# A change to a kernel

A Trainium2 kernel in raw Bass. Each change is traced through the code before it is run; then its result is given, and at the end why.

## The inputs

From the reference program:

~~~python
D_MODEL = 1024
BATCH = 1
SEQ = 1024
DEPTH = 2
DEC_BATCH = 8
DEC_SEQ = 4
PAST_LEN = 256
PAGE_SIZE = 128
N_A_LAYERS = DEPTH // 2
N_B_LAYERS = DEPTH - N_A_LAYERS
SGU_CHUNK = 128
SGU_GROUPS = 8
SGU_GROUP_DIM = D_MODEL // SGU_GROUPS
N_HEADS = 16
HEAD_DIM = D_MODEL // N_HEADS
SB_BLOCK = 128
SB_BIAS_INIT = -8.0
D_FF = ((8 * D_MODEL // 3 + 255) // 256) * 256
NORM_EPS = 1e-6
kernel_name = 'yoco_sgu_stickbreaking_decode_step'
_drawn_inputs = setup_inputs
def setup_inputs(seed: int = 0) -> dict:
    key = jax.random.key(seed)
    ks = jax.random.split(key, 24)
    n_pages = PAST_LEN // PAGE_SIZE
    n_used = DEC_BATCH * n_pages
    n_phys = (n_used * 5) // 4
    def w(k, shape, fan_in):
        return jax.random.normal(k, shape, jnp.float32) * (fan_in ** -0.5)
    def gain(k, shape):
        return 1.0 + 0.02 * jax.random.normal(k, shape, jnp.float32)
    perm = jax.random.permutation(ks[4], n_phys)[:n_used]
    page_table = perm.reshape(DEC_BATCH, n_pages).astype(jnp.int32)
    return {
        'x_prompt': jax.random.normal(ks[0], (BATCH, SEQ, D_MODEL), jnp.float32),
        'x_sample': jax.random.normal(ks[1], (DEC_BATCH, DEC_SEQ, D_MODEL), jnp.float32),
        'cache_k': jax.random.normal(ks[2], (n_phys, PAGE_SIZE, N_HEADS, HEAD_DIM), jnp.float32),
        'cache_v': jax.random.normal(ks[3], (n_phys, PAGE_SIZE, N_HEADS, HEAD_DIM), jnp.float32),
        'page_table': page_table,
        'norm_mix_g': gain(ks[5], (DEPTH, D_MODEL)),
        'a_w_in': w(ks[6], (N_A_LAYERS, D_MODEL, 2 * D_MODEL), D_MODEL),
        'a_v_g': gain(ks[7], (N_A_LAYERS, D_MODEL)),
        'a_ws': w(ks[8], (N_A_LAYERS, SGU_GROUPS, SGU_CHUNK, SGU_CHUNK), SGU_CHUNK),
        'a_bs': 1.0 + 0.02 * jax.random.normal(ks[9], (N_A_LAYERS, SGU_GROUPS, SGU_CHUNK), jnp.float32),
        'a_w_out': w(ks[10], (N_A_LAYERS, D_MODEL, D_MODEL), D_MODEL),
        'kv_norm_g': gain(ks[11], (D_MODEL,)),
        'w_k': w(ks[12], (D_MODEL, D_MODEL), D_MODEL),
        'w_v': w(ks[13], (D_MODEL, D_MODEL), D_MODEL),
        'b_w_q': w(ks[14], (N_B_LAYERS, D_MODEL, D_MODEL), D_MODEL),
        'b_sb_bias': SB_BIAS_INIT + 0.1 * jax.random.normal(ks[21], (N_B_LAYERS, N_HEADS), jnp.float32),
        'b_w_o': w(ks[15], (N_B_LAYERS, D_MODEL, D_MODEL), D_MODEL),
        'norm_ffn_g': gain(ks[16], (DEPTH, D_MODEL)),
        'w_gate': w(ks[17], (DEPTH, D_MODEL, D_FF), D_MODEL),
        'w_up': w(ks[18], (DEPTH, D_MODEL, D_FF), D_MODEL),
        'w_down': w(ks[19], (DEPTH, D_FF, D_MODEL), D_FF),
        'norm_final_g': gain(ks[20], (D_MODEL,)),
    }
def setup_inputs(seed=0):
    import zlib
    import numpy as np
    out = dict(_drawn_inputs(seed))
    spreads = {}
    factors = {'cache_k': 6.479,
     'cache_v': 5.131,
     'a_v_g': 8.328,
     'a_bs': 4.701,
     'kv_norm_g': 7.724,
     'b_w_q': 4.004,
     'b_sb_bias': 8.0,
     'norm_ffn_g': 3.193,
     'norm_final_g': 8.565}
    for name, (base, spread) in spreads.items():
        noise = np.random.default_rng([zlib.crc32(name.encode()), seed]).standard_normal(out[name].shape)
        drawn = base * np.exp(spread * noise) if base else spread * noise
        out[name] = __import__('jax').numpy.asarray(drawn.astype(out[name].dtype))
    for name, factor in factors.items():
        out[name] = (out[name] * factor).astype(out[name].dtype)
    return out
~~~

## The kernel

This version passes the check below. Parts that the changes do not touch are left out, as marked.

~~~python
from contextlib import ExitStack
import concourse.bass as bass
from concourse import mybir
P = 128
F32 = mybir.dt.float32
F32R = mybir.dt.float32r
BF16 = mybir.dt.bfloat16
I32 = mybir.dt.int32
ALU = mybir.AluOpType
ACT = mybir.ActivationFunctionType
D = 1024
KT = D // P
SEQ = 1024
DB, DL = 8, 4
RS = DB * DL
R = SEQ + RS
RT = SEQ // P
NC = 3
CH = R // NC
HEADS, HD = 16, 64
PAIRS = HEADS // 2
DFF = 2816
FT = DFF // P
FG = FT // 2
# ... lines 25 to 27 left out
TB = 512
# ... lines 29 to 31 left out
Q_FFN = [24, 24 + 6 * FG]
Q_END = Q_FFN[1] + 6 * FG
R_O = 3 * PAIRS
HALF = D // 2
JOBS = ([(R_O + n // 2, n % 2) for n in range(12)] + [(n // 2, n % 2) for n in range(2 * R_O)]
# ... lines 37 to 44 left out
T_WOUT = T_SGU + 3 * KT
T_FFN = [T_WOUT + KT, 0]
T_KQV = T_FFN[0] + 4 * FG + 8 * FG
T_O = T_KQV + 2
T_FFN[1] = T_O + KT
# ... lines 50 to 52 left out
X_NORM = [3 + 2 * RT + 1]
X_NORM.append(X_NORM[0] + NC)
X_VT = X_NORM[1] + NC
X_NORM.append(X_VT + 3 * KT)
X_NORM.append(X_NORM[2] + NC)
X_KV = X_NORM[3] + NC
# ... lines 59 to 65 stand in the diff
    s = 11 + 2 * g if g < 6 else 16 + g
    return u, s
def freed_by():
    f = {}
    for n in range(KT):
        f[Q_SGU + n] = T_SGU + n + 1
        f[Q_SGU + KT + n] = T_SGU + tile_of_gate(n)[0] + 1
        f[Q_WOUT + n] = T_WOUT + n + 1
    for q0, t0 in zip(Q_FFN, T_FFN):
        for n in range(4):
            f[q0 + n] = t0 + n + 1
# ... lines 77 to 89 left out
CW, CS = (384, 384, 288), (0, 384, 768)
CP = (384, 384, 256)
V_CHUNKS = (2, 1, 0)
V_PARTS = ((6, 8), (3, 6), (0, 3))
X_ORDER = [("c", 0), ("p", 0), ("v", 2), ("c", 1), ("p", 1), ("v", 1), ("c", 2), ("v", 0), ("p", 2), ("c", 3),
           ("k", 0), ("c", 4), ("p", 3), ("k", 1), ("c", 5), ("k", 2), ("c", 6), ("c", 7), ("c", 8)]
X_LAST = [("c", 0), ("p", 0), ("v", 2), ("c", 1), ("v", 1), ("p", 1), ("c", 2), ("p", 2), ("p", 3), ("v", 0),
          ("u", 0), ("u", 1), ("u", 2), ("u", 3), ("u", 4), ("u", 5), ("u", 6), ("u", 7), ("u", 8)]
AUX_ORDER = [x for x in X_ORDER if x[0] in "kpv"]
AUX_LAST = [x for x in X_LAST if x[0] in "kpv"]
NA = len(AUX_ORDER)
def aux_at(p, item, more=True):
    order = AUX_ORDER if more else AUX_LAST
    return X_ATT + NA * p + order.index(item)
U_TILES = (2, 1, 0)
# ... lines 105 to 111 stand in the diff
        return (p, c, s - lag) if s - lag < NS else None
    return (p - 1, 1 - c, s - lag + NS) if not isinstance(p, int) or p > 0 else None
def yoco_step(nc, x_prompt, x_sample, cache_k, cache_v, page_table, norm_mix_g, a_w_in, a_v_g, a_ws, a_bs, a_w_out,
              kv_norm_g, w_k, w_v, b_w_q, b_sb_bias, b_w_o, norm_ffn_g, w_gate, w_up, w_down, norm_final_g,
              y_prompt, y_sample, k_prompt, v_prompt, k_sample, v_sample, sgu_v):
    ds = bass.ds
    n_phys = cache_k.shape[0]
    with ExitStack() as ctx:
        def sb(name, shape, dt=F32, where=ctx):
            return where.enter_context(nc.sbuf_tensor(name, shape, dt))
        def sem(name):
            return ctx.enter_context(nc.semaphore(name))
# ... lines 124 to 132 left out
        scratch = sb("scratch", [P, R])
# ... lines 134 to 138 left out
        ident = sb("ident", [P, P])
        ident_b = sb("ident_b", [P, P], BF16)
        mask_b = sb("mask_b", [P, P], BF16)
        neg_ones = sb("neg_ones", [P, P])
# ... lines 143 to 145 left out
        gains = sb("gains", [P, 7 * KT])
        ones_col = sb("ones_col", [P, KT])
        eps = sb("eps", [P, 1])
        head_bias = sb("head_bias", [P, HEADS])
        pair_bias = sb("pair_bias", [P, 2, 2])
        r_col = sb("r_col", [P, RT + 1])
# ... lines 152 to 195 left out
        with ExitStack() as att:
# ... lines 197 to 204 left out
            k_page_t = sb("k_page_t", [P, 2, PG, P], where=att)
            v_page = sb("v_page", [P, DB * PAGES, P], where=att)
# ... lines 207 to 209 left out
        zb_flat = zb[:].rearrange("p n e t -> p (n e t)")
        k_first, q_first = zb_flat[:, 0:R], zb_flat[:, R:2 * R]
        k_row_first = sp[:].rearrange("p n e t -> p (n e t)")[:, 0:(RT + 1) * P].rearrange("p (c m) -> p c m", m=P)
        o_t = scratch
        with ExitStack() as ffn1:
            near_again = sb("near_again", [P, 2, KT, R], where=ffn1)
# ... lines 216 to 223 stand in the diff
        kept_lo = nc.dram_tensor("kept_lo", (NJ // 2, P, D), F32, kind="Internal").ap()
        ys_row = r_row[0:RS, 0:D]
        ps = ctx.enter_context(nc.psum_tensor("ps", [P, 6, TB], F32))
        aux = ctx.enter_context(nc.psum_tensor("aux", [P, 2, TB], F32))
        const_in = sem("const_in")
        gain_in = sem("gain_in")
# ... lines 230 to 235 left out
        w_ready = sem("w_ready")
# ... lines 237 to 242 left out
        tile_done = sem("tile_done")
        tile_out = sem("tile_out")
        aux_done = sem("aux_done")
        aux_out = sem("aux_out")
# ... lines 247 to 250 left out
        sq_added = sem("sq_added")
        r_done = sem("r_done")
# ... lines 253 to 265 left out
        hid_ready = sem("hid_ready")
# ... lines 267 to 306 left out
        s_m = sem("s_m")
        s_l = sem("s_l")
        s_spd = sem("s_spd")
        s_c = sem("s_c")
        s_ad = sem("s_ad")
        s_pv = sem("s_pv")
# ... lines 313 to 320 stand in the diff
        def chunks(ap):
            return ap.rearrange("p (c j) -> p c j", c=NC)
        def slot(q):
            for q0, tiles in zip(Q_FFN, FFN_TILES):
                if q0 <= q < q0 + 6 * FG and (q - q0) % 4 >= 2:
                    return tiles[0][:, (q - q0) % 2], tiles[1][:, (q - q0) % 2]
            n = (q + (q >= Q_FFN[1])) % 2
            return w_hi[:, n], w_lo[:, n]
# ... lines 329 to 342 left out
        ys2 = y_sample.rearrange("b l d -> (b l) d")
# ... lines 344 to 347 left out
        def _(sync):
# ... lines 349 to 353 left out
            def load(q, src, par):
                if not isinstance(q, int) or q >= 2:
                    sync.wait_ge(w_ready, q - 1)
                dst = w_raw[:, par, :]
                if len(src.shape) == 3:
                    dst = dst.rearrange("p (k m) -> p k m", k=KT)
# ... lines 360 to 396 left out
            def store_part(j, i=0):
                at, half = j // 2 + 6 * i, j % 2
                sync.wait_ge(pre_ready, j + 12 * i + 1)
                for kept, part in ((kept_hi, pre_hi), (kept_lo, pre_lo)):
                    dst = kept[ds(at, 1)].rearrange("o p d -> (o p) d")
                    sync.dma_start(dst[:, half * HALF:half * HALF + HALF], as32(part[:])).then_inc(pre_out, 16)
            def load_part(j, i=0):
                r, half = JOBS[j]
# ... lines 405 to 426 left out
            def slab(r, slot_r, par, used, value):
# ... lines 428 to 512 left out
            sync.wait_ge(unit_done, 3 * NC)
            for n in (1, 2):
                for dst, kept in ((w_hi, kept_hi), (w_lo, kept_lo)):
                    src = kept[ds(kept_at(R_O + n), 1)].rearrange("o p d -> (o p) d")[:, U_K * P:]
                    at, w = (KT - U_K) * (n - 1) * P, (KT - U_K) * P
                    sync.dma_start(as32(dst[:, 0, at:at + w]), src).then_inc(slab_in[0], 16)
            for n in range(4, KT):
                slab(R_O + n, R_O + n + 1, (n + 1) % 2, tile_done, T_O + (1 if n == 4 else n - 1))
            for n in range(2, 4):
                ffn_load(1, n)
            for i in range(0, (FG - 1) // 2):
                for c in range(12):
# ... lines 525 to 533 stand in the diff
            gp = nc.gpsimd
            gp.memset(ident[:], 0.0)
            gp.memset(neg_ones[:], -1.0)
            gp.memset(neg_tri[:], -1.0)
            gp.memset(scratch[:, 0:P], 0.0)
            gp.memset(eps[:], EPS)
            gp.memset(ones_col[:], 1.0)
            gp.memset(r_col[:], 0.0)
# ... lines 542 to 553 left out
            gp.tensor_copy(mask_b[:], scratch[:, 0:P]).then_inc(pool_const, 1)
            def split(q, step, i, par, gain, scaled, ring=2, used=tile_done):
                at = q + step * i
                half = at // 2 if isinstance(at, int) else q // 2 + (step // 2) * i
                pool.wait_ge(raw_in[par], 16 * (half + 1))
# ... lines 559 to 563 left out
                hi, lo = (x.rearrange("p (k m) -> p k m", k=KT) for x in slot(q))
                if gain is None:
                    one = ones_col[:].unsqueeze(2).to_broadcast([P, KT, P])
                    gp.tensor_tensor(hi, raw, one, ALU.mult).then_inc(w_hi_done, 1)
# ... lines 568 to 574 left out
            scaled = 0
# ... lines 576 to 579 left out
            for n in range(2):
                pool.wait_ge(aux_out, X_WS + n + 1)
                part = ws_t[:, 4 * n:4 * n + 4, :]
# ... lines 583 to 596 left out
            def job(j, i=0):
                r, at = JOBS[j][0], j + 12 * i
# ... lines 599 to 602 left out
                raw, hi, lo = (x[:].rearrange("p (k m) -> p k m", k=KT // 2) for x in (pre_raw, pre_hi, pre_lo))
# ... lines 604 to 615 left out
            q0 = Q_FFN[0]
# ... lines 617 to 650 left out
        def _(pe):
            mm = nc.tensor.matmul
            def bank_free(t):
                if not isinstance(t, int) or t >= 2:
                    pe.wait_ge(tile_out, t - 1)
# ... lines 656 to 673 left out
            def aux_free(x):
                if not isinstance(x, int) or x >= 2:
                    pe.wait_ge(aux_out, x - 1)
            def row_sums(event):
                pe.wait_ge(sq_added, KT * event)
                for c in range(NC):
                    x = X_NORM[event] + c
                    aux_free(x)
                    mm(aux[:, x % 2, 0:CH], neg_ones[:], scratch[:, c * CH:c * CH + CH],
                       start=True, stop=True).then_inc(aux_done, 1)
            def to_rows(src, x, par):
                for rnd in range(3):
                    aux_free(x + rnd)
                    bank = aux[:, (par + rnd) % 2, :]
                    if rnd < 2:
                        for c in range(4):
                            at = (4 * rnd + c) * P
                            last = nc.tensor.transpose(bank[:, c * P:c * P + P], src[:, at:at + P], ident[:])
                    else:
                        last = nc.tensor.transpose(bank[0:RS, 0:P], src[:, SEQ:R], ident[:])
                    last.then_inc(aux_done, 1)
# ... lines 695 to 697 left out
            for r in range(RT):
                pe.wait_ge(x_in_s[r], 16)
                for n in range(2):
                    x = X_ROWS + 2 * r + n
                    aux_free(x)
                    for c in range(4):
                        at = (4 * n + c) * P
# ... lines 705 to 741 left out
            def spatial(g, par, t, tpar):
                pe.wait_ge(aux_out, X_VT + 3 * g + 3)
# ... lines 744 to 749 left out
                mm(out[:, SEQ:R], sgu_row[0:RS, par, RT, :], w32.rearrange("p o t -> p (o t)"),
                   start=True, stop=True).then_inc(tile_done, 1)
# ... lines 752 to 763 left out
            spatial(6, 0, 22, 0)
            spatial(7, 1, 23, 1)
            def projections(t0, q0, first_input, source):
                project(t0, 0, q0, q0, first_input, source)
                project(t0 + 1, 1, q0 + 1, q0 + 1, source=source)
                for i in range(1, KT // 2):
# ... lines 770 to 782 stand in the diff
                        bank_free(t + n)
                        out = ps[:, 3 * (n % 2):3 * (n % 2) + 3, :]
                        ns = slice(n * P, n * P + P)
                        for f in range(2):
                            hi, lo = slot(slab + f)
                            for m, (w, x) in enumerate(((hi, hid_hi), (hi, hid_lo), (lo, hid_hi))):
                                for c in range(NC):
# ... lines 790 to 797 stand in the diff
                    project(t0 + n, n % 2, q0 + n, q0 + n, source=source)
                for i in range(0, (FG - 1) // 2):
                    for c in range(2):
                        for n in range(4):
# ... lines 802 to 808 stand in the diff
            zs = aux[:, 1, 0:3 * SC]
            o_rows = aux[:, 1, 2 * P:4 * P].rearrange("p (h d) -> p h d", h=2)
            o_turned = aux[:, 1, 0:2 * P].rearrange("p (h r) -> p h r", h=2)
            def scores(p, c, s):
                b, j, c0 = STEPS[s]
                if s == 0:
# ... lines 815 to 818 left out
                for m, (kn, qn) in enumerate(((K_HI, Q_HI), (K_HI, Q_LO), (K_LO, Q_HI))):
                    for e in range(2):
                        rows = slice(HD * e, HD * e + HD)
# ... lines 822 to 871 left out
            def sample_scores(p, c, rnd):
                pe.wait_ge(aux_out, aux_at(p, ("p", rnd), not isinstance(p, int) or p < PAIRS - 1) + 1)
                for i in range(PG):
                    b, j = divmod(PG * rnd + i, PAGES)
                    at = j * SC + b * 2 * DL
# ... lines 877 to 883 left out
            def x_turn(p, c, item, more):
                order = X_ORDER if more else X_LAST
                at = order.index(item)
# ... lines 887 to 897 left out
                if kind == "c":
# ... lines 899 to 905 left out
                    hi, lo = slab_slot(r_of)
                    cols = slice(CS[chunk], CS[chunk] + CW[chunk])
# ... lines 908 to 1143 left out
            pe.wait_ge(aux_out, X_NORM[4])
            pe.wait_ge(unit_out, NC * len(U_TILES))
            for i, n in enumerate(O_ORDER):
# ... lines 1147 to 1155 left out
                hi, lo = w_hi[:, slot_n], w_lo[:, slot_n]
                first_k = U_K if n in U_TILES else 0
                for k in range(first_k, KT):
                    if i == 0:
                        pe.wait_ge(in_ready, 32 + k + 1)
                    at = k if n not in (1, 2) else (KT - U_K) * (n - 1) + k - U_K
                    ks = slice(at * P, at * P + P)
                    for m, (w, x) in enumerate(((hi, in_hi), (hi, in_lo), (lo, in_hi))):
                        for c in range(NC):
                            last = mm(out[:, c, 0:CH], w[:, ks], x[:, k, c * CH:c * CH + CH],
# ... lines 1166 to 1179 stand in the diff
            def squares(k, src, buf, src_sem, value):
                act.wait_ge(src_sem, value)
                if not isinstance(k, int) or k >= 2:
                    act.wait_ge(sq_added, k - 1)
                fn(buf, src, ACT.Square).then_inc(sq_done, 1)
            def rms(event):
                for c in range(NC):
                    x = X_NORM[event] + c
                    act.wait_ge(aux_done, x + 1)
                    fn(scratch[:, c * CH:c * CH + CH], aux[:, x % 2, 0:CH], ACT.Sqrt, bias=eps[:, 0:1],
                       scale=-1.0 / D).then_inc(aux_out, 1)
            def rows_out(x, par, dst):
                for rnd in range(3):
                    act.wait_ge(aux_done, x + rnd + 1)
                    bank = aux[:, (par + rnd) % 2, :]
                    if rnd < 2:
                        nc.scalar.copy(dst[:, 4 * rnd:4 * rnd + 4, :],
                                       bank.rearrange("p (c m) -> p c m", c=4)).then_inc(aux_out, 1)
                    else:
                        nc.scalar.copy(dst[0:RS, RT, :], bank[0:RS, 0:P]).then_inc(aux_out, 1)
            def high(src, slot_k, dst=in_hi, gain=None):
                if gain is None:
                    nc.scalar.copy(dst[:, slot_k, :], src).then_inc(hi_done, 1)
                else:
                    col = KT * gain + slot_k
                    nc.scalar.mul(dst[:, slot_k, :], src, gains[:, col:col + 1]).then_inc(hi_done, 1)
            act.wait_ge(aux_done, 1)
            nc.scalar.copy(gains[:], aux[:, 0, 0:7 * KT]).then_inc(aux_out, 1)
            for r in range(RT):
# ... lines 1209 to 1211 left out
                fn(load_sq[:, r % 2, 0:D], x_in[:, r, :], ACT.Square, accum_out=r_col[:, r:r + 1]).then_inc(x_sq, 1)
# ... lines 1213 to 1233 left out
            def gelu_u(g, par, t):
# ... lines 1235 to 1237 left out
                fn(u_t[:, par, :], ev[:, par, :], ACT.Gelu).then_inc(u_act, 1)
# ... lines 1239 to 1241 left out
            def v_rows_out(g, par, turn, done_t):
                if done_t is not None:
                    act.wait_ge(tile_done, done_t)
                    act.wait_ge(sgu_out[par], 16 * turn)
                rows_out(X_VT + 3 * g, (X_VT + 3 * par) % 2, sgu_row[:, par])
                act.wait_ge(aux_out, X_VT + 3 * g + 3)
                act.dma_start(sgu2[:, ds(g * P, P)], sgu_row[0:RS, par, RT, :]).then_inc(sgu_out[par], 16)
# ... lines 1249 to 1258 left out
            for g in range(KT):
                act.wait_ge(y_ready, g + 1)
                if g == 0:
                    act.wait_ge(tile_done, tile_of_gate(KT - 1)[0] + 1)
                high(v_all[:, g, :], g, near_hi)
            def residual(t0, k0, buf, last_t, gain=None, dst=in_hi, order=range(KT)):
                act.wait_ge(tile_done, last_t)
                for i, n in enumerate(order):
                    squares(k0 + i, h[:, n, :], buf(i), tile_out, t0 + i + 1)
                    high(h[:, n, :], n, dst, gain)
            for n in range(2):
# ... lines 1270 to 1285 stand in the diff
                rms(event)
                def hidden(t, f, buf, ff, free_t):
                    act.wait_ge(tile_out, t + 1)
                    fn(gate[:, ff, :], gate[:, ff, :], ACT.Silu).then_inc(silu_done, 1)
                    act.wait_ge(prod_done, FT * layer + f + 1)
                    if free_t is not None:
                        act.wait_ge(tile_done, free_t)
                    nc.scalar.copy(hid_hi[:, buf, ff, :], up[:, ff, :]).then_inc(hid_hi_done, 1)
                for ff in range(2):
                    hidden(t0 + 2 * ff, ff, 0, ff, None)
                for ff in range(2):
                    hidden(t0 + 4 + 2 * ff, 2 + ff, 1, ff, None)
                for i in range(0, (FG - 3) // 2):
                    for c in range(2):
                        for ff in range(2):
                            hidden(t0 + 16 + 24 * i + 12 * c + 2 * ff, 4 + 4 * i + 2 * c + ff, c, ff,
                                   t0 + 16 + 24 * i + 12 * c)
                t = t0 + 4 + 12 * (FG - 2)
                for ff in range(2):
                    hidden(t + 2 * ff, FT - 2 + ff, 0, ff, t)
# ... lines 1306 to 1316 stand in the diff
            zs = aux[:, 1, 0:3 * SC]
            def biased(p, c, s):
                b, j, c0 = STEPS[s]
                act.wait_ge(z_done, NS * p + s + 1)
                if s >= 3 or not isinstance(p, int) or p > 0:
                    act.wait_ge(a_split, NS * p + s - 2)
                for e in range(2):
                    last = fn(zb[:, s % 3, e, c0:TB], ps[:, e, c0:TB], ACT.Identity, bias=pair_bias[:, c, e:e + 1],
                              scale=HD ** -0.5)
                last.then_inc(zb_done, 1)
            def weights(p, c, s):
# ... lines 1328 to 1333 left out
                fn(z, z, ACT.Exp).then_inc(a_done, 1)
            def exp_part(p, c, s):
# ... lines 1336 to 1338 left out
                fn(z, z, ACT.Exp).then_inc(e_done, 1)
            def log_part(p, c, s):
# ... lines 1341 to 1343 left out
                fn(z, z, ACT.Ln, bias=1.0).then_inc(l_done, 1)
            def rows_copied(bank, rnd, dst, x):
                act.wait_ge(aux_done, x + 1)
                if rnd < 2:
                    nc.scalar.copy(dst, bank[:, 0:3 * P].rearrange("p (c m) -> p c m", c=3)).then_inc(aux_out, 1)
# ... lines 1349 to 1394 left out
            def crossed(p, b):
# ... lines 1396 to 1400 left out
                cols = slice(TB * b, TB * b + TB)
# ... lines 1402 to 1576 left out
            def split_first(t, n, src):
                act.wait_ge(tile_out, T_KQV + t + 1)
                nc.scalar.copy(kq[:, 0, n, :], src[:, 0:SEQ]).then_inc(kq_hi, 3)
# ... lines 1580 to 1583 left out
            act.wait_ge(aux_out, X_KV + 3)
# ... lines 1585 to 1590 left out
                pair(p, p % 2)
            last_pair(PAIRS - 1, 1)
            act.wait_ge(o_out, 2 * PAIRS)
            act.wait_ge(s_out, PAIRS)
            high(o_t[:], KT - 1)
            act.wait_ge(k_out, 32 + 64 * (PAIRS - 1))
# ... lines 1597 to 1614 stand in the diff
            def low(k, src, slot_k, hi=in_hi, lo=in_lo, gain=None):
                dve.wait_ge(hi_done, k + 1)
                if gain is None:
                    vec.tensor_tensor(lo[:, slot_k, :], src, as32(hi[:, slot_k, :]), ALU.subtract)\
                        .then_inc(in_ready, 1)
                else:
                    col = KT * gain + slot_k
                    vec.scalar_tensor_tensor(lo[:, slot_k, :], src, gains[:, col:col + 1], as32(hi[:, slot_k, :]),
                                             ALU.mult, ALU.subtract).then_inc(in_ready, 1)
            def add_squares(k, buf, first):
                dve.wait_ge(sq_done, k + 1)
                if first:
                    vec.tensor_copy(scratch[:], buf).then_inc(sq_added, 1)
                else:
                    dve.wait_ge(sq_added, k)
                    vec.tensor_tensor(scratch[:], scratch[:], buf, ALU.add).then_inc(sq_added, 1)
            def row_scale(event, dst):
                dve.wait_ge(aux_out, X_NORM[event] + NC)
                vec.reciprocal(dst[:], scratch[:]).then_inc(r_done, 1)
                dve.wait_ge(r_done, event + 1)
            def scaled_out(t, par, dst):
                dve.wait_ge(tile_done, t + 1)
                vec.tensor_tensor(chunks(dst), ps[:, 3 * par:3 * par + 3, 0:CH], chunks(r_row[:]), ALU.mult)\
                    .then_inc(tile_out, 1)
            dve.wait_ge(pool_const, 3)
            dve.wait_ge(aux_out, 1)
            for r in range(RT):
                for n in range(2):
                    x = X_ROWS + 2 * r + n
                    dve.wait_ge(aux_done, x + 1)
                    vec.tensor_copy(h[:, 4 * n:4 * n + 4, r * P:r * P + P],
                                    aux[:, x % 2, :].rearrange("p (c m) -> p c m", c=4)).then_inc(aux_out, 1)
# ... lines 1647 to 1668 left out
            for g in range(KT):
                vec.scalar_tensor_tensor(v_all[:, g, :], v_all[:, g, :], gains[:, KT * G_V + g:KT * G_V + g + 1],
                                         r_v[:], ALU.mult, ALU.mult).then_inc(v_normed, 1)
            scaled_out(9, 1, ev[:, 1, :])
            dve.wait_ge(const_in, 32)
            def gated(g, par, t, tpar):
                dve.wait_ge(tile_done, t + 1)
# ... lines 1676 to 1678 left out
                vec.tensor_tensor(vg[:, 0:SEQ].rearrange("p (c t) -> p c t", t=P),
                                  s[:, 0:SEQ].rearrange("p (c t) -> p c t", t=P),
                                  bg.to_broadcast([P, RT, P]), ALU.add).then_inc(s_added, 1)
                vec.tensor_tensor(vg[:, SEQ:R].rearrange("p (b t) -> p b t", t=DL),
                                  s[:, SEQ:R].rearrange("p (b t) -> p b t", t=DL),
                                  bg[:, :, 0:DL].to_broadcast([P, DB, DL]), ALU.add).then_inc(tile_out, 1)
                dve.wait_ge(tile_out, t + 1)
                dve.wait_ge(s_added, g + 1)
                dve.wait_ge(u_act, g + 1)
                vec.tensor_tensor(vg, vg, u_t[:, par, :], ALU.mult).then_inc(y_ready, 1)
# ... lines 1689 to 1694 left out
            for g in range(KT):
                if g == 4:
                    gated(7, 1, 23, 1)
                low(8 + g, v_all[:, g, :], g, near_hi, near_lo)
            def residual(t0, k0, buf, first_in, gain=None, dst=(in_hi, in_lo), h_from=None, order=range(KT)):
                for i, n in enumerate(order):
                    if h_from is not None:
                        dve.wait_ge(h_from[n], 16)
# ... lines 1703 to 1719 stand in the diff
            def ffn(layer, event, first_in):
                t0 = T_FFN[layer]
                hid_hi, hid_lo, gate, up = FFN_TILES[layer][2:]
                row_scale(event, r_row)
                def hidden_low(f, buf, ff):
                    dve.wait_ge(hid_hi_done, FT * layer + f + 1)
                    vec.tensor_tensor(hid_lo[:, buf, ff, :], up[:, ff, :], as32(hid_hi[:, buf, ff, :]),
                                      ALU.subtract).then_inc(hid_ready, 1)
                def hidden(t, f, buf, ff, now=True):
                    scaled_out(t, 0, gate[:, ff, :])
                    scaled_out(t + 1, 1, up[:, ff, :])
                    dve.wait_ge(tile_out, t + 2)
                    dve.wait_ge(silu_done, FT * layer + f + 1)
                    vec.tensor_tensor(up[:, ff, :], gate[:, ff, :], up[:, ff, :], ALU.mult).then_inc(prod_done, 1)
                    if now:
                        hidden_low(f, buf, ff)
                for ff in range(2):
                    hidden(t0 + 2 * ff, ff, 0, ff)
                for i in range(0, (FG - 1) // 2):
                    for c in range(2):
                        for ff in range(2):
                            hidden(t0 + 4 + 24 * i + 12 * c + 2 * ff, 2 + 4 * i + 2 * c + ff, (c + 1) % 2, ff,
                                   now=ff == 0)
                        for n in range(KT):
                            dve.wait_ge(tile_done, t0 + 8 + 24 * i + 12 * c + n + 1)
                            vec.tensor_tensor(chunks(h[:, n, :]), chunks(h[:, n, :]),
# ... lines 1746 to 1752 stand in the diff
            def capped(p, c, s):
                b, j, c0 = STEPS[s]
                dve.wait_ge(zb_done, NS * p + s + 1)
                if isinstance(p, int) and p == 0 and s < 2:
                    dve.wait_ge(k_out, 32)
                if s >= 2 or not isinstance(p, int) or p > 0:
# ... lines 1759 to 1777 left out
            def softplus_low(p, c, s):
                b, j, c0 = STEPS[s]
                hi, lo = (sp_parts[s % 2][:, x, :, c0:TB] for x in range(2))
                dve.wait_ge(sp_hi_done, NS * p + s + 1)
                vec.tensor_tensor(lo, sp[:, s % 2, :, c0:TB], as32(hi), ALU.subtract).then_inc(sp_split, 1)
# ... lines 1783 to 1792 left out
            def chunk_evicted(p, c, r, more):
# ... lines 1794 to 1804 left out
                dst = staged[:, chunk].rearrange("p c m -> p (c m)")[:, 0:w]
                dve.wait_ge(chunk_done, 9 * p + r + 1)
                vec.tensor_tensor(dst, aux[:, 0, 0:w], r_row[:, CS[chunk]:CS[chunk] + w], ALU.mult).then_inc(chunk_out, 1)
            def k_low(p, c, r):
                n, chunk = divmod(r, NC)
                src = staged[:, chunk].rearrange("p c m -> p (c m)")
                cols = slice(CS[chunk], CS[chunk] + CP[chunk])
# ... lines 1812 to 1824 left out
            def out(p, b):
                dve.wait_ge(o_crossed, 2 * p + 2 - b)
                for e in range(2):
                    rows, cols = slice(HD * e, HD * e + HD), slice(TB * b, TB * b + TB)
                    last = vec.tensor_tensor(o_t[rows, cols], ps[rows, 4 + e, :], o_t[rows, cols], ALU.add)
                last.then_inc(o_out, 1)
            def sample_out(p):
                dve.wait_ge(s_turned, p + 1)
                for e in range(2):
                    rows = slice(HD * e, HD * e + HD)
# ... lines 1835 to 1840 left out
            def unit_added(a):
                n, chunk = U_TILES[a // NC], a % NC
                cols = slice(chunk * CH, chunk * CH + CH)
# ... lines 1844 to 1848 left out
            def q_block(p):
                if not isinstance(p, int) or p > 0:
                    dve.wait_ge(s_scored, 4 * p)
                for e in range(2):
                    rows = slice(HD * e, HD * e + HD)
# ... lines 1854 to 2086 left out
            vec.tensor_copy(k_s[:, 0, :], k_first[:, SEQ:R]).then_inc(k_s_done, 1)
            first_low(1, q_first)
            vec.memset(v_row[:, RT, :], 0.0)
            vec.tensor_copy(q_s[:], q_first[:, SEQ:R])
# ... lines 2091 to 2093 left out
            pair(0, 0, past=False)
            for p in range(1, PAIRS - 1):
                pair(p, p % 2)
            last_pair(PAIRS - 1, 1)
            low(32 + KT - 1, o_t[:], KT - 1)
            dve.wait_ge(k_out, 32 + 64 * (PAIRS - 1))
# ... lines 2100 to 2114 stand in the diff
_OUTS = [(1, SEQ, D), (DB, DL, D), (1, SEQ, HEADS, HD), (1, SEQ, HEADS, HD), (DB, DL, HEADS, HD),
         (DB, DL, HEADS, HD), (1, DB, DL, D)]
def kernel(**inputs):
    import numpy as _np
    import concourse.bacc as _bacc
    from concourse.bass_utils import run_bass_kernel_spmd as _run
    nc = _bacc.Bacc("TRN2", target_bir_lowering=False, num_devices=1)
    arrays, args = {}, []
    for name in _INS:
        a = _np.ascontiguousarray(inputs[name])
        arrays[f"in_{name}_dram"] = a
        args.append(nc.dram_tensor(f"in_{name}_dram", a.shape, mybir.dt.from_np(a.dtype), kind="ExternalInput").ap())
    for i, shape in enumerate(_OUTS):
        args.append(nc.dram_tensor(f"out_{i}_dram", shape, F32, kind="ExternalOutput").ap())
# ... lines 2129 to 2131 left out
~~~

## The check

Each version is built for the chip and then run in the instruction-level simulator with its race detector on. The run must end, and the outputs must be finite and agree with the reference within bounds. A version can fail by a data race, a semaphore race, a deadlock, NaN or inf, wrong values, a read of memory that it has not written, or a refusal by the build. The simulator fills memory that was never written with NaN and refuses most reads of bytes that still belong to an earlier tile.

## Change 1, to the kernel above

~~~diff
--- before.py
+++ after.py
@@ -59,7 +59,6 @@
 X_ATT = X_KV + 3
 X_NORM.append(X_ATT + 10 * PAIRS - 3)
 X_Y = X_NORM[4] + NC
-X_FINAL = X_Y + 3 * KT
 G_MIX0, G_MIX1, G_V, G_KV, G_FFN0, G_FFN1, G_FINAL = range(7)
 def tile_of_gate(g):
     u = 8 + g if g < 2 else 10 + 2 * (g - 2)
@@ -105,7 +104,16 @@
 U_K = 6
 O_ORDER = (3, 0, 1, 2, 4, 5, 6, 7)
 PG = 4
-Y_DVE = 5
+Y_ROWS = (P, P, P, P, P, P, P, P, RS)
+Y_BLOCKS = ((0, 1, 2), (3, 4, 5), (6, 7, RT))
+Y_AFTER = {}
+for _c in range(NC):
+    for _j in range(3):
+        Y_AFTER.setdefault(KT * _c + 4 + _j, []).append((_c, 0, _j))
+        Y_AFTER.setdefault(min(KT * _c + KT + _j, KT * NC - 1), []).append((_c, 1, _j))
+Y_LAST = {Y_BLOCKS[_c][_j]: (_c, 1, _j) for _c in range(NC) for _j in range(3)}
+def y_part(c, half, j):
+    return 6 * c + 3 * half + j
 SC = DB * 2 * DL
 def lagging(p, c, s, lag):
     if s >= lag:
@@ -216,8 +224,10 @@
             ffn1_tiles = ffn_tiles(1, ffn1)
         FFN_TILES = (ffn0_tiles, ffn1_tiles)
         with ExitStack() as fin:
-            y_t = sb("y_t", [P, KT, R], where=fin)
             y_row = sb("y_row", [P, RT, D], where=fin)
+            y_gain = sb("y_gain", [P, D], where=fin)
+            y_sum = sb("y_sum", [P, 2, RT + 1], where=fin)
+            y_sq = sb("y_sq", [P, 2, 4 * P], where=fin)
         h_dram = nc.dram_tensor("h_kept", (KT, P, R), F32, kind="Internal").ap()
         o_dram = nc.dram_tensor("o_kept", (PAIRS - 1, P, R), F32, kind="Internal").ap()
         kept_hi = nc.dram_tensor("kept_hi", (NJ // 2, P, D), F32, kind="Internal").ap()
@@ -313,8 +323,15 @@
         s_rows = sem("s_rows")
         s_turned = sem("s_turned")
         s_out = sem("s_out")
-        y_done = sem("y_done")
+        y_gain_in = sem("y_gain_in")
+        unit_made = sem("unit_made")
+        unit_summed = sem("unit_summed")
+        y_turned = sem("y_turned")
+        y_squared = sem("y_squared")
+        y_copied = sem("y_copied")
+        r_summed = sem("r_summed")
         r_root = sem("r_root")
+        r_inverse = sem("r_inverse")
         y_dve = sem("y_dve")
         y_act = sem("y_act")
         y_out = sem("y_out")
@@ -525,9 +542,13 @@
                     ffn_load(1, 4 + c, i)
             for n in range(2):
                 ffn_load(1, 6 * FG - 2 + n)
-            for c in range(Y_DVE):
-                sync.wait_ge(y_dve, c + 1)
+            sync.wait_ge(tile_done, T_FFN[1] + 12 * FG - 8)
+            sync.dma_start(y_gain[:], norm_final_g.rearrange("(o d) -> o d", o=1).to_broadcast([P, D])).then_inc(y_gain_in, 16)
+            for c in range(RT - 1):
+                sync.wait_ge(y_act, c + 1)
                 sync.dma_start(y_prompt[0, c * P:c * P + P, :], y_row[:, c, :]).then_inc(y_out, 16)
+            sync.wait_ge(y_dve, 2)
+            sync.dma_start(ys2[:], ys_row).then_inc(y_out, 16)
             sync.wait_ge(y_out, 16 * (RT + 1))
         @block.gpsimd
         def _(pool):
@@ -770,13 +791,42 @@
                     for c in range(2):
                         project(t0 + 2 * i + c, c, q0 + 2 * i + c, q0 + c, source=source)
             projections(T_WOUT, Q_WOUT, 8, near_in)
-            def result_to_rows(n):
-                pe.wait_ge(y_done, n + 1)
-                to_rows(y_t[:, n, :], X_Y + 3 * n, (X_Y + 3 * n) % 2)
+            def turned_part(c, half, j):
+                a, b = y_part(c, half, j), Y_BLOCKS[c][j]
+                pe.wait_ge(unit_summed, KT * c + 4 * half + 4)
+                if a < 2:
+                    pe.wait_ge(aux_out, X_Y + a - 1)
+                else:
+                    pe.wait_ge(y_squared, a - 1)
+                    pe.wait_ge(y_copied, a - 1)
+                rows = Y_ROWS[b]
+                for n in range(4):
+                    last = nc.tensor.transpose(aux[0:rows, a % 2, n * P:n * P + P],
+                                               h[:, 4 * half + n, b * P:b * P + rows], ident[:])
+                last.then_inc(y_turned, 1)
+            def last_sums(t, buf, q, slab):
+                pe.wait_ge(hid_ready, 2 * FT)
+                pe.wait_ge(w_ready, q + 2)
+                hid_hi, hid_lo = FFN_TILES[1][2:4]
+                for u in range(KT * NC):
+                    c, n = divmod(u, KT)
+                    if u in (0, 3):
+                        bank_free(t + u // 3)
+                    elif u >= 6:
+                        pe.wait_ge(unit_summed, u - 5)
+                    ns, cols = slice(n * P, n * P + P), slice(CS[c], CS[c] + CW[c])
+                    for f in range(2):
+                        hi, lo = slot(slab + f)
+                        for m, (w, x) in enumerate(((hi, hid_hi), (hi, hid_lo), (lo, hid_hi))):
+                            last = mm(ps[:, u % 6, 0:CW[c]], w[:, ns], x[:, buf, f, cols],
+                                      start=(f == 0 and m == 0), stop=(f == 1 and m == 2))
+                    last.then_inc(unit_made, 1)
+                    for part in Y_AFTER.get(u, ()):
+                        turned_part(*part)
             def ffn(layer, first_input, event, source):
                 t0, q0 = T_FFN[layer], Q_FFN[layer]
                 hid_hi, hid_lo = FFN_TILES[layer][2:4]
-                def down(t, g, g_at, buf, q, slab, with_result=False):
+                def down(t, g, g_at, buf, q, slab):
                     pe.wait_ge(hid_ready, FT * layer + 2 * g_at + 2)
                     pe.wait_ge(w_ready, q + 2)
                     for n in range(KT):
@@ -790,8 +840,6 @@
                                     last = mm(out[:, c, 0:CH], w[:, ns], x[:, buf, f, c * CH:c * CH + CH],
                                               start=(f == 0 and m == 0), stop=(f == 1 and m == 2))
                         last.then_inc(tile_done, 1)
-                        if with_result and n >= 2:
-                            result_to_rows(n - 2)
                 project(t0, 0, q0, q0, first_input, source)
                 row_sums(event)
                 for n in range(1, 4):
@@ -802,7 +850,10 @@
                             project(t0 + 4 + 24 * i + 12 * c + n, n % 2, q0 + 4 + 12 * i + 6 * c + n,
                                     q0 + 4 + 6 * c + n, source=source)
                         down(t0 + 8 + 24 * i + 12 * c, c, 2 * i + c, c, q0 + 8 + 12 * i + 6 * c, q0 + 8 + 6 * c)
-                down(t0 + 12 * FG - 8, 0, FG - 1, 0, q0 + 6 * FG - 2, q0 + 6 * FG - 2, layer == 1)
+                if layer == 0:
+                    down(t0 + 12 * FG - 8, 0, FG - 1, 0, q0 + 6 * FG - 2, q0 + 6 * FG - 2)
+                else:
+                    last_sums(t0 + 12 * FG - 8, 0, q0 + 6 * FG - 2, q0 + 6 * FG - 2)
             far_in = (in_hi, in_lo)
             ffn(0, 16, 2, far_in)
             xb = aux[:, 0, :]
@@ -1166,14 +1217,6 @@
                                       start=(k == first_k and m == 0), stop=(k == KT - 1 and m == 2))
                 last.then_inc(tile_done, 1)
             ffn(1, 40, 4, near_in)
-            for n in range(KT - 2, KT):
-                result_to_rows(n)
-            pe.wait_ge(sq_added, KT * 5)
-            aux_free(X_FINAL)
-            for c in range(RT):
-                mm(aux[:, X_FINAL % 2, c:c + 1], scratch[:, c * P:c * P + P], neg_ones[:, 0:1], start=True, stop=True)
-            mm(aux[0:RS, X_FINAL % 2, RT:RT + 1], scratch[:, SEQ:R], neg_ones[:, 0:1],
-               start=True, stop=True).then_inc(aux_done, 1)
         @block.scalar
         def _(act):
             fn = nc.scalar.activation
@@ -1270,16 +1313,36 @@
                 act.wait_ge(sgu_out[n], 16 * KT // 2)
             act.wait_ge(in_ready, 2 * KT)
             residual(T_WOUT, 8, lambda n: (mix_sq, r_row)[n % 2][:], T_WOUT, G_FFN0)
-            def result_rows_out(n):
-                for rnd in range(3):
-                    x = X_Y + 3 * n + rnd
-                    act.wait_ge(aux_done, x + 1)
-                    bank = aux[:, x % 2, :]
-                    if rnd < 2:
-                        nc.scalar.copy(y_row[:, 4 * rnd:4 * rnd + 4, n * P:n * P + P],
-                                       bank.rearrange("p (c m) -> p c m", c=4)).then_inc(aux_out, 1)
-                    else:
-                        nc.scalar.copy(ys_row[:, n * P:n * P + P], bank[0:RS, 0:P]).then_inc(aux_out, 1)
+            def y_parts():
+                def part_squared(c, half, j):
+                    a, b = y_part(c, half, j), Y_BLOCKS[c][j]
+                    rows = Y_ROWS[b]
+                    act.wait_ge(y_turned, a + 1)
+                    if a >= 2:
+                        act.wait_ge(y_squared, a - 1)
+                    fn(y_sq[0:rows, a % 2, :], aux[0:rows, a % 2, :], ACT.Square,
+                       accum_out=y_sum[0:rows, half, b:b + 1]).then_inc(y_squared, 1)
+                def root(c, at, rows, n):
+                    act.wait_ge(r_summed, n)
+                    fn(r_col[0:rows, at], r_col[0:rows, at], ACT.Sqrt, bias=eps[0:rows, 0:1], scale=1.0 / D).then_inc(r_root, 1)
+                def scaled(b, n):
+                    act.wait_ge(r_inverse, n)
+                    act.wait_ge(y_copied, y_part(*Y_LAST[b]) + 1)
+                    nc.scalar.mul(y_row[:, b, :], y_row[:, b, :], r_col[:, b:b + 1]).then_inc(y_act, 1)
+                for c in range(NC):
+                    for j in range(3):
+                        part_squared(c, 0, j)
+                        if c > 0:
+                            scaled(3 * c - 3 + j, c)
+                    for j in range(3):
+                        part_squared(c, 1, j)
+                    if c < 2:
+                        root(c, slice(3 * c, 3 * c + 3), P, c + 1)
+                root(2, slice(6, 8), P, 3)
+                root(2, slice(8, 9), RS, 4)
+                scaled(6, 3)
+                act.wait_ge(y_dve, 1)
+                act.dma_start(y_prompt[0, 7 * P:8 * P, :], y_row[:, 7, :]).then_inc(y_out, 16)
             def ffn(layer, event, last):
                 t0 = T_FFN[layer]
                 hid_hi, hid_lo, gate, up = FFN_TILES[layer][2:]
@@ -1306,11 +1369,7 @@
                 if not last:
                     residual(t0 + 12 * FG - 8, 16, lambda n: gate[:, n % 2, :], t0 + 12 * FG - 8)
                     return
-                for n in range(KT + 1):
-                    if n < KT:
-                        squares(32 + n, h[:, n, :], gate[:, n % 2, :], tile_out, t0 + 12 * FG - 8 + n + 1)
-                    if n >= 1:
-                        result_rows_out(n - 1)
+                y_parts()
             ffn(0, 2, False)
             rms(3)
             xb = aux[:, 0, :]
@@ -1597,18 +1656,6 @@
             act.wait_ge(v_out, 32 * PAIRS)
             residual(T_O, 24, lambda n: (mix_sq, r_row)[n % 2][:], T_O, G_FFN1, near_hi, O_ORDER)
             ffn(1, 4, True)
-            act.wait_ge(aux_done, X_FINAL + 1)
-            fn(r_col[:, 0:RT], aux[:, X_FINAL % 2, 0:RT], ACT.Sqrt, bias=eps[:, 0:1], scale=-1.0 / D)
-            fn(r_col[0:RS, RT:RT + 1], aux[0:RS, X_FINAL % 2, RT:RT + 1], ACT.Sqrt, bias=eps[0:RS, 0:1],
-               scale=-1.0 / D).then_inc(r_root, 1)
-            act.wait_ge(aux_out, X_FINAL)
-            act.wait_ge(r_done, 7)
-            for n, c in enumerate(range(Y_DVE, RT)):
-                nc.scalar.mul(y_row[:, c, :], y_row[:, c, :], r_col[:, c:c + 1]).then_inc(y_act, 1)
-                act.wait_ge(y_act, n + 1)
-                act.dma_start(y_prompt[0, c * P:c * P + P, :], y_row[:, c, :]).then_inc(y_out, 16)
-            act.wait_ge(y_dve, Y_DVE + 1)
-            act.dma_start(ys2[:], ys_row).then_inc(y_out, 16)
         @block.vector
         def _(dve):
             vec = nc.vector
@@ -1703,17 +1750,49 @@
                     dve.wait_ge(tile_done, t0 + i + 1)
                     vec.tensor_tensor(chunks(h[:, n, :]), chunks(h[:, n, :]), ps[:, 3 * (i % 2):3 * (i % 2) + 3, 0:CH],
                                       ALU.add).then_inc(tile_out, 1)
-                    if first_in is None:
-                        dve.wait_ge(tile_out, t0 + i + 1)
-                        vec.tensor_scalar(y_t[:, n, :], h[:, n, :], gains[:, KT * G_FINAL + n:KT * G_FINAL + n + 1],
-                                          None, ALU.mult).then_inc(y_done, 1)
                     if i >= 1:
                         add_squares(k0 + i - 1, buf(i - 1), i == 1)
-                        if first_in is not None:
-                            low(first_in + i - 1, h[:, order[i - 1], :], order[i - 1], *dst, gain)
-                if first_in is not None:
-                    low(first_in + KT - 1, h[:, order[KT - 1], :], order[KT - 1], *dst, gain)
+                        low(first_in + i - 1, h[:, order[i - 1], :], order[i - 1], *dst, gain)
+                low(first_in + KT - 1, h[:, order[KT - 1], :], order[KT - 1], *dst, gain)
                 add_squares(k0 + KT - 1, buf(KT - 1), False)
+            def y_parts():
+                def summed(u):
+                    c, n = divmod(u, KT)
+                    cols = slice(CS[c], CS[c] + CW[c])
+                    dve.wait_ge(unit_made, u + 1)
+                    vec.tensor_tensor(h[:, n, cols], h[:, n, cols], ps[:, u % 6, 0:CW[c]], ALU.add).then_inc(unit_summed, 1)
+                def part_copied(c, half, j):
+                    a, b = y_part(c, half, j), Y_BLOCKS[c][j]
+                    rows, cols = Y_ROWS[b], slice(4 * P * half, 4 * P * half + 4 * P)
+                    dst = y_row[:, b, cols] if b < RT else ys_row[:, cols]
+                    if a == 0:
+                        dve.wait_ge(y_gain_in, 16)
+                    dve.wait_ge(y_turned, a + 1)
+                    vec.tensor_tensor(dst, aux[0:rows, a % 2, :], y_gain[0:rows, cols], ALU.mult).then_inc(y_copied, 1)
+                def row_sums(at, rows, part):
+                    dve.wait_ge(y_squared, part + 1)
+                    vec.tensor_tensor(r_col[0:rows, at], y_sum[0:rows, 0, at], y_sum[0:rows, 1, at], ALU.add)\
+                        .then_inc(r_summed, 1)
+                def inverse(at, rows, n):
+                    dve.wait_ge(r_root, n)
+                    vec.reciprocal(r_col[0:rows, at], r_col[0:rows, at]).then_inc(r_inverse, 1)
+                for u in range(KT * NC):
+                    c, n = divmod(u, KT)
+                    summed(u)
+                    if c > 0 and n == 3:
+                        row_sums(slice(3 * c - 3, 3 * c), P, y_part(c - 1, 1, 2))
+                    for part in Y_AFTER.get(u, ()):
+                        part_copied(*part)
+                    if c > 0 and n == 4:
+                        inverse(slice(3 * c - 3, 3 * c), P, c)
+                row_sums(slice(6, 8), P, y_part(2, 1, 1))
+                row_sums(slice(8, 9), RS, y_part(2, 1, 2))
+                inverse(slice(6, 8), P, 3)
+                dve.wait_ge(r_inverse, 3)
+                vec.tensor_scalar(y_row[:, 7, :], y_row[:, 7, :], r_col[:, 7:8], None, ALU.mult).then_inc(y_dve, 1)
+                inverse(slice(8, 9), RS, 4)
+                dve.wait_ge(r_inverse, 4)
+                vec.tensor_scalar(ys_row, ys_row, r_col[0:RS, 8:9], None, ALU.mult).then_inc(y_dve, 1)
             for n in range(2):
                 dve.wait_ge(sgu_out[n], 16 * KT // 2)
             residual(T_WOUT, 8, lambda n: (mix_sq, r_row)[n % 2][:], 16, G_FFN0)
@@ -1746,7 +1825,10 @@
                                               ps[:, 3 * (n % 2):3 * (n % 2) + 3, 0:CH], ALU.add).then_inc(tile_out, 1)
                             if n == 0:
                                 hidden_low(3 + 4 * i + 2 * c, (c + 1) % 2, 1)
-                residual(t0 + 12 * FG - 8, 16 if layer == 0 else 32, lambda n: gate[:, n % 2, :], first_in)
+                if layer == 0:
+                    residual(t0 + 12 * FG - 8, 16, lambda n: gate[:, n % 2, :], first_in)
+                else:
+                    y_parts()
             ffn(0, 2, 24)
             row_scale(3, r_row)
             zs = aux[:, 1, 0:3 * SC]
@@ -2100,15 +2182,6 @@
             dve.wait_ge(v_out, 32 * PAIRS)
             residual(T_O, 24, lambda n: (mix_sq, r_row)[n % 2][:], 40, G_FFN1, (near_hi, near_lo), h_back, O_ORDER)
             ffn(1, 4, None)
-            dve.wait_ge(r_root, 1)
-            vec.reciprocal(r_col[:, 0:RT], r_col[:, 0:RT]).then_inc(r_done, 1)
-            vec.reciprocal(r_col[0:RS, RT:RT + 1], r_col[0:RS, RT:RT + 1]).then_inc(r_done, 1)
-            dve.wait_ge(r_done, 7)
-            dve.wait_ge(aux_out, X_FINAL)
-            for c in range(Y_DVE):
-                vec.tensor_scalar(y_row[:, c, :], y_row[:, c, :], r_col[:, c:c + 1], None, ALU.mult)\
-                    .then_inc(y_dve, 1)
-            vec.tensor_scalar(ys_row, ys_row, r_col[0:RS, RT:RT + 1], None, ALU.mult).then_inc(y_dve, 1)
 _INS = ['x_prompt', 'x_sample', 'cache_k', 'cache_v', 'page_table', 'norm_mix_g', 'a_w_in', 'a_v_g', 'a_ws', 'a_bs',
         'a_w_out', 'kv_norm_g', 'w_k', 'w_v', 'b_w_q', 'b_sb_bias', 'b_w_o', 'norm_ffn_g', 'w_gate', 'w_up',
         'w_down', 'norm_final_g']
~~~

### Trace

1. Hunks in order.
   - Constants: `X_FINAL` and `Y_DVE` go; `Y_ROWS`, `Y_BLOCKS`, `Y_AFTER`, `Y_LAST`, `y_part` arrive.
   - `fin` tiles: `y_t` goes; `y_row` moves to the front; `y_gain`, `y_sum`, `y_sq` are added.
   - Semaphores: `y_done` goes; nine are added, counting `y_gain_in` and `unit_made` through `r_inverse`, with `r_root` kept.
   - Sync: a gain load, seven row stores and the sample store.
   - PE: `turned_part` and `last_sums` replace the last `down` of layer 1; they use `ps` banks u%6 and `aux` banks a%2.
   - PE tail: the `result_to_rows` calls and the final sums go.
   - ACT: `y_parts` replaces squares, row copies and the final scaling.
   - DVE: `y_parts` replaces the last residual and the final scaling.

2. Schedule table. `Y_AFTER` gives, for c=0, half 0 at u=4,5,6 and half 1 at u=8,9,10. For c=1 these are 12-14 and 16-18. For c=2 they are 20-22, and `min(..., 23)` puts all three of half 1 at u=23. The part numbers 6c+3h+j then run 0..17 in issue order on PE, ACT and DVE. Chunk columns 0..383, 384..767, 768..1055 match blocks (0,1,2), (3,4,5), (6,7,8), with block 8 being 32 rows.

3. Does `fin` land on live bytes? `y_row` is 32768 bytes, `y_gain` 4096, `y_sum` 72, `y_sq` 4096: 41032. The old pair took 66560. `near_again` at the head of `ffn1` takes 2*8*1056*4 = 67584, so the new tiles stay inside it if both stacks start at one base, as the printed nesting shows. Its last reader is the projection at t0+115. The gain DMA waits `tile_done` for t0+124, past that. ACT's `y_sq` and DVE's `y_row` first wait `y_turned`, which PE raises after the projections. Closed by those waits.

4. `ps` banks. `bank_free(t)` before u=0 asks `tile_out` >= t-1, so tile t-2 (banks 0-2) is evicted; u=3 asks >= t, freeing banks 3-5. At u=6, `unit_summed` >= 1 frees bank 0; at u=23, >= 18 covers unit 17, the previous user of bank 5. Width 384 or 288 fits 512. Each unit's first matmul has `start`, and no other group is open in its bank. Closed.

5. First use of `aux`. X_NORM[0]=20, [1]=23, X_VT=26, [2]=50, [3]=53, X_KV=56, X_ATT=59, [4]=136, X_Y=139. Part 0 uses bank 0 and waits `aux_out` >= 138. But event 138 itself is in bank 0. Is its eviction ordered? Part 0 also waits `unit_summed` >= 4, and DVE reached unit 0 only after `row_scale(event, r_row)` waited `aux_out` >= X_NORM[4]+NC = 139. Closed by that line, not by the direct wait. Later parts, from a = 2 on, wait `y_squared` and `y_copied` >= a-1, which is exactly part a-2 done by both readers.

6. Does PE transpose finished data? c=0 half 0 waits 4 units, half 1 waits 8; c=2 half 1 waits 24. DVE's `summed(u)` precedes its `part_copied` for the same u, so u=23 does not block. The new in-place addition reads `h[:, n]` last written at tile t-8+n; u=3 waited `tile_out` >= t, which covers n=7. The earlier n are covered at u=0. Closed.

7. Deadlock walk. At u=11 DVE `row_sums` waits `y_squared` >= 6; part 5 was turned at u=10. ACT then runs `root(0)` on `r_summed` 1, giving `r_root` 1. At u=12 DVE copies part 6, then inverts, giving `r_inverse` 1. ACT squares part 6, then scales block 0. PE at u=13 needs `y_squared` and `y_copied` >= 6 beside `unit_summed` >= 12. For c=2, u=19 waits 12 and u=20 inverts 2. At the end ACT squares all 18, DVE sums on 17 and 18, the roots give 3 and 4, the inverses give 3 and 4. No cycle.

8. Output counts. ACT scales blocks 0..5 in the loops and 6 after, so `y_act` ends at 7; sync stores seven. `y_dve` 1 releases block 7 on ACT, 2 releases `ys2`. `y_out` gets nine increments of 16, equal to 16*(RT+1). Sharing it is harmless, since only the full total is waited for.

9. Same-engine reads. DVE scales `y_row[:, 7, :]`, written by parts 13 and 16, with no `y_copied` wait. Is that a stale read? `dve.wait_ge(r_inverse, 3)` waits for a later DVE instruction's completion, and the Trainium skill calls the Vector queue strict FIFO and says its pipeline empties before the next op. The copy therefore precedes the inverse that signalled. `ys_row` is likewise behind `r_inverse` 4. `ys_row` aliases `r_row`, whose last readers are earlier DVE `scaled_out` calls. Closed.

10. Values and legality. `y_sum` has both halves, each written by its own `accum_out`; the sum with `scale=1.0 / D`, `eps` and reciprocal gives the norm. The gain is applied in row form before it. The old minus sign went with `neg_ones`. `y_sum` is never cleared: does `accum_out` add to old memory? The Trainium skill describes summing along the free dimension into the engine's accumulator and then an output, not a seed read from memory; `r_col`'s memset does not settle it. DVE takes one PSUM input per addition or multiplication. The gain source broadcast is a repeated source, which is allowed for DMA.

11. Two readers of one `aux` bank. ACT `fn(y_sq..., aux[0:rows, a % 2, :], ACT.Square` and DVE `vec.tensor_tensor(dst, aux[0:rows, a % 2, :], ...` both wait `y_turned` >= a+1. Does anything separate them? No: neither waits the other's semaphore for the same a. The Trainium skill (PSUM) states that two engines reading one bank and quadrant at once raise a collision on silicon, reads against reads included. No byte changes between these reads, so there is no ordinary data race. Whether the check's detector treats unordered reads as a bank conflict is not shown. This stays open, a real hazard on hardware.

12. Remaining removals. No printed line still waits on `y_done`, `X_FINAL`, `sq_added` 40 or `r_done` 7. The final `tile_done` and `tile_out` counts have no printed waiter. PE's `hid_ready` 2*FT = 44 matches FT + 2*10 + 2.

13. Weighing. Every write is ordered against its readers and the counts meet. The riskiest new access is the first transpose into `aux` bank 0, closed by `row_scale`'s wait for 139. The one live doubt is the unordered ACT and DVE reads of one bank, which would be reported as B if read pairs count. The forecast is a pass, with that reservation.

Verdict before the run: it passes the check (chance of passing: 66 in 100).

### Result

The version failed with a data race.

~~~text
PsumBankConflict: PSUM bank conflict (core 0): Activation READ(aux) and the earlier DVE READ(aux) both use PSUM bank 6, partitions 0-31, and nothing orders them: the earlier instruction is DVE instruction #1361 and engine Activation is only synchronized with DVE instructions through #1359.
Prior Instruction I-29429 : DVE TensorTensor wait:S[y_turned]>=1 out=[dt.float32@y_row_set:[[8192, 128], [1, 512]]] in=[dt.float32@aux_set:[[1024, 128], [1, 512]], dt.float32@y_gain_set:[[1024, 128], [1, 512]]] op=AluOpType.mult  update:S[y_copied]++1
Current Instruction I-26316 : ACT Activation wait:S[y_turned]>=1 out=[dt.float32@y_sq_set:[[1024, 128], [1, 512]], dt.float32@y_sum_set:[[18, 128], [1, 1]]] in=[dt.float32@aux_set:[[1024, 128], [1, 512]], 0, 1, 0] func=ActivationFunctionType.Square  update:S[y_squared]++1
~~~

## Trying a fix

Step 11 found this fault. PSUM bank 6 is `aux` bank 0, and wait `y_turned` >= 1 marks part 0 on both engines. DVE instruction #1361 is `part_copied`, beyond Activation's known #1359. `part_squared` needs `y_copied` >= a + 1, which also covers bank 1.

~~~diff
--- before.py
+++ after.py
@@ -1319,4 +1319,5 @@
                     rows = Y_ROWS[b]
                     act.wait_ge(y_turned, a + 1)
+                    act.wait_ge(y_copied, a + 1)
                     if a >= 2:
                         act.wait_ge(y_squared, a - 1)
~~~

Every ACT read of part a now follows the DVE read of part a, and PE already waits for both before part a + 2. The new risk is a cycle. DVE copies parts 5 and 11 before its waits for `y_squared` 6 and 12, part 6 before `r_root` 1, and part 17 before the final sums, so none appears. A second fault hidden by the first, such as one around the reused `fin` memory, remains possible. Chance of passing: 85 in 100.

The patched version passed the check.

The run passed, so the check finds no unordered pair and no deadlock in the patched version; it was not run on a chip. The patch cures the fault: the one wait stands inside `part_squared` and covers all 18 parts and both `aux` banks. It gives up the freedom of ACT's square and DVE's multiplication of one part to run together, which was itself the fault. No printed line needs the same mend.

## Why change 1 failed

The deciding rule comes from the Trainium skill (PSUM): two engines may not access one bank and quadrant at once, two reads included, so a shared wait on the producer does not suffice. Before the change `result_rows_out` on ACT was the only reader of the turned rows in `aux`, and the squares read `h`.

On a chip the skill reports `PSUM_COLLISION` and mostly wrong data when such reads overlap, so harm is possible there; this kernel was not run on one.

The trace in hindsight. Step 11 found the pair and quoted the right rule, then left it open: "Whether the check's detector treats unordered reads as a bank conflict is not shown." The rule as quoted had to count as a fault. The step's remark that no byte changes was beside the point, since the conflict concerns bank access. Step 13 then outweighed a stated hardware hazard with the clean write orders. Step 5 had noted both readers and checked only PE's reuse of the bank.

Step 9 leaned partly on the pipeline emptying before the next op. The Trainium skill says that this flush does not make a same-engine read after a write safe; what orders the read is the wait on `r_inverse`, raised by a later DVE instruction. Step 1 says "nine are added"; the diff adds eight: `y_gain_in`, `unit_made`, `unit_summed`, `y_turned`, `y_squared`, `y_copied`, `r_summed`, `r_inverse`. Step 12 says that the final `tile_done` and `tile_out` counts have no printed waiter. That holds only for the old final counts, `T_FFN[1] + 12 * FG`. In the changed version both end at `T_FFN[1] + 12 * FG - 8`; the gain load waits for that `tile_done` count, and `bank_free` before unit 3 waits for that `tile_out` count.

The figures 41032 bytes, X_Y = 139 and `hid_ready` 44 hold. The walk in step 7 also stays free of a cycle in the patched version, as its run confirms.

To carry over. When a change gives one PSUM bank and quadrant a second reading engine, check that waits order the two readers, directly or through another engine; a shared wait on the producer alone leaves a read-read bank conflict.
